# A change to a kernel

A Trainium2 kernel in raw Bass. Each change is traced through the code before it is run; then its result is given, and at the end why.

## The inputs

From the reference program:

~~~python
D_MODEL = 1024
BATCH = 1
SEQ = 512
DEPTH = 1
GRID_W = 64
CTX_LEN = 256
D_MIX = D_MODEL
D_REC = D_MIX // 2
D_ATT = D_MIX - D_REC
HEAD_DIM = 64
N_ATT_HEADS = D_ATT // HEAD_DIM
N_REC_BLOCKS = 8
REC_BLOCK = D_REC // N_REC_BLOCKS
CONV_W = 4
CONV_PAD_LEFT = 2
LRU_C = 8.0
WIN_ROWS = 8
WIN_COLS = 16
D_FF = 2816
N_MOD = 9
RES_W_FFN = 0.5
EPS = 1e-6
NEG_INF = -1e30
C_RG = D_REC
C_Q = 2 * D_REC
C_K = C_Q + D_ATT
C_V = C_K + D_ATT
D_IN = C_V + D_ATT
kernel_name = "hybrid_rglru_natten_macaron_dit_layer"
_drawn_inputs = setup_inputs
def setup_inputs(seed: int = 0) -> dict:
    key = jax.random.key(seed)
    ks = jax.random.split(key, 24)
    nrm = jax.random.normal
    f32 = jnp.float32
    lam_u = jax.random.uniform(ks[20], (DEPTH, 2, D_REC), f32, 0.9, 0.999)
    a0 = lam_u ** (1.0 / LRU_C)
    return {
        "x": nrm(ks[0], (BATCH, SEQ, D_MODEL), f32),
        "c": nrm(ks[1], (BATCH, D_MODEL), f32),
        "ctx": nrm(ks[2], (BATCH, CTX_LEN, D_MODEL), f32),
        "c_ctx": nrm(ks[3], (D_MODEL,), f32),
        "w_mod": nrm(ks[4], (DEPTH, D_MODEL, N_MOD * D_MODEL), f32) * D_MODEL ** -0.5,
        "b_mod": nrm(ks[5], (DEPTH, N_MOD * D_MODEL), f32) * 0.02,
        "norm_pre": 1.0 + 0.05 * nrm(ks[6], (DEPTH, 3, D_MODEL), f32),
        "norm_post": 1.0 + 0.05 * nrm(ks[7], (DEPTH, 3, D_MODEL), f32),
        "ffn1_w_gu": nrm(ks[8], (DEPTH, D_MODEL, 2 * D_FF), f32) * D_MODEL ** -0.5,
        "ffn1_w_down": nrm(ks[9], (DEPTH, D_FF, D_MODEL), f32) * D_FF ** -0.5,
        "ffn2_w_gu": nrm(ks[10], (DEPTH, D_MODEL, 2 * D_FF), f32) * D_MODEL ** -0.5,
        "ffn2_w_down": nrm(ks[11], (DEPTH, D_FF, D_MODEL), f32) * D_FF ** -0.5,
        "w_in": nrm(ks[12], (DEPTH, D_MODEL, D_IN), f32) * D_MODEL ** -0.5,
        "w_out": nrm(ks[13], (DEPTH, D_MIX, D_MODEL), f32) * D_MIX ** -0.5,
        "conv_w": nrm(ks[14], (DEPTH, CONV_W, D_REC), f32) * CONV_W ** -0.5,
        "conv_b": nrm(ks[15], (DEPTH, D_REC), f32) * 0.02,
        "lru_wa": nrm(ks[16], (DEPTH, 2, N_REC_BLOCKS, REC_BLOCK, REC_BLOCK), f32) * REC_BLOCK ** -0.5,
        "lru_ba": nrm(ks[17], (DEPTH, 2, D_REC), f32) * 0.02,
        "lru_wx": nrm(ks[18], (DEPTH, 2, N_REC_BLOCKS, REC_BLOCK, REC_BLOCK), f32) * REC_BLOCK ** -0.5,
        "lru_bx": nrm(ks[19], (DEPTH, 2, D_REC), f32) * 0.02,
        "lru_lambda": jnp.log(a0) - jnp.log1p(-a0),
        "na_rpb": nrm(ks[21], (DEPTH, N_ATT_HEADS, 2 * WIN_ROWS - 1, 2 * WIN_COLS - 1), f32) * 0.1,
    }
def setup_inputs(seed=0):
    import zlib
    import numpy as np
    out = dict(_drawn_inputs(seed))
    spreads = {}
    factors = {'conv_b': 3.67, 'lru_ba': 49.223, 'lru_bx': 8.0, 'na_rpb': 50.909}
    for name, (base, spread) in spreads.items():
        noise = np.random.default_rng([zlib.crc32(name.encode()), seed]).standard_normal(out[name].shape)
        drawn = base * np.exp(spread * noise) if base else spread * noise
        out[name] = __import__('jax').numpy.asarray(drawn.astype(out[name].dtype))
    for name, factor in factors.items():
        out[name] = (out[name] * factor).astype(out[name].dtype)
    return out
~~~

## The kernel

This version passes the check below. Parts that the changes do not touch are left out, as marked.

~~~python
from contextlib import ExitStack
import concourse.bass as bass
from concourse import mybir
F32 = mybir.dt.float32
F32R = mybir.dt.float32r
ALU = mybir.AluOpType
ACT = mybir.ActivationFunctionType
AX_X = mybir.AxisListType.X
P = 128
D = 1024
KC = D // P
HALF_D = D // 2
LAT, CTX = 512, 256
# ... lines 14 to 17 left out
FC = FF // P
PAIRS = FC // 2 - 1
# ... lines 20 to 25 left out
KCOLS = 32
# ... lines 27 to 39 left out
R_C, R_CC, R_BMOD, R_PRE, N_R1 = 0, 8, 16, 88, 112
# ... lines 41 to 46 left out
N_XKVQ, N_IN, N_OUT = 16, 20, 8
T_OUT = N_IN
N_MIX = T_OUT + N_OUT
MOD_GROUPS = 8
MOD_CHUNKS = 7 * KC // MOD_GROUPS
MOD_COLS = MOD_CHUNKS * P
GROUPS = [0, 3, 4, 2, 1]
# ... lines 54 to 69 left out
def known(v):
    return isinstance(v, int)
def build(nc, x, c, ctx_in, c_ctx, w_mod, b_mod, norm_pre, norm_post, w_gu1, w_dn1, w_gu2, w_dn2,
# ... lines 73 to 80 left out
    rpb_rows = nc.dram_tensor("rpb_rows", (ROWS, NH, ROWS, GRID_W), F32, kind="Internal").ap()
    rpb_full = nc.dram_tensor("rpb_full", (3, P, NH, LOCK), F32, kind="Internal").ap()
    with ExitStack() as ctx:
# ... lines 84 to 91 left out
        M_O = W_O + 3 * SLOTS * 4 * D
# ... lines 93 to 109 left out
        MRAW = at("MRAW", M_O + 18432, [P, 2, 2, MOD_COLS])
        MACC = at("MACC", M_O + 32768, [P, 2, MOD_COLS])
        MH = at("MH", M_O + 39936, [P, 2, MOD_COLS], F32R)
        ML = at("ML", M_O + 47104, [P, 2, MOD_COLS], F32R)
# ... lines 114 to 125 left out
        V = at("V", M_O + 42176, [P, HPAIRS, TOK])
# ... lines 127 to 133 left out
        def v_hi(j, cols):
            return HH[:, j, cols] if j < 8 else HL[:, j - 8, cols]
        def v_lo(j, cols):
            if j >= 8:
                return VCL[:, j - 8, cols]
            o = LAT * (j % 2)
            return (WH, WL)[j // 4][:, 4 + (j % 4) // 2, o + cols.start:o + cols.stop]
# ... lines 141 to 166 left out
        def small(name, shape, dt=F32):
# ... lines 168 to 172 left out
            assert base + so[0] <= 229344
            return t
        IDENT = small("IDENT", [P, P])
        MOD = small("MOD", [P, 72, 2])
        C1 = small("C1", [P, N_R1])
        C2 = small("C2", [P, N_R2])
        CS = small("CS", [P, KC, 2])
# ... lines 180 to 190 left out
        PS = ctx.enter_context(nc.psum_tensor("PS", [P, 8, 512], F32))
# ... lines 192 to 197 left out
        mod_in = [sem(f"mod_in{i}") for i in range(2)]
# ... lines 199 to 204 left out
        mrow_act, mrow_dve, mod01_turned, mod01_made, a_made, mod_own, mod_hi, mod_lo, mod_red, mod_made = (
            sem(n) for n in ("mrow_act", "mrow_dve", "mod01_turned", "mod01_made", "a_made", "mod_own", "mod_hi",
                             "mod_lo", "mod_red", "mod_made"))
# ... lines 208 to 213 left out
        y_ready, y_added, diag_made, grow_ps, grow_made, ysum, yg_pool, yg_dve, resid, onesr_set = (sem(n) for n in (
            "y_ready", "y_added", "diag_made", "grow_ps", "grow_made", "ysum", "yg_pool", "yg_dve", "resid",
            "onesr_set"))
# ... lines 217 to 224 left out
        PRE_T, POST_T = [NTT, NTT, NLT], [NTT, NLT, NLT]
# ... lines 226 to 233 left out
        def ffn_counts(n):
            ntok = TOK if n == 0 else LAT
            return ntok, 2 * ntok // P, n * (FC // 2), n * (PAIRS + 1) * 2 * NTT
        def added_before(n):
            return n * PAIRS * 2 * NTT
# ... lines 239 to 249 left out
        def _(sp):
            def load(s, u, src):
                if not known(u) or u > RAW[s]:
# ... lines 253 to 256 left out
                if len(src.shape) == 3:
                    dst = dst.rearrange("p (k n) -> p k n", n=src.shape[2])
                sp.dma_start(dst, src).then_inc(landed[s], 16)
            def ds(off, n):
                return slice(off, off + n) if known(off) else bass.ds(off, n)
            def at_cols(w, off, n):
                return col_range(w)[:, :, off:off + n] if known(off) else col_range(w)[:, :, bass.ds(off, n)]
            def mix_load(t):
                s, u = mix_use(t)
                if t < T_OUT:
                    src = at_cols(w_in, GROUPS[t // 4] * 512 + (t % 4) * P, P)
                else:
                    src = row_blocks(w_out)[t - T_OUT]
                load(s, u, src)
            def ffn_loads(n, w_gu, w_dn, uses, B, A, Dn):
                def up(slots, use, chunk):
                    for g in range(2):
                        load(slots[g], uses[slots[g]] + use, at_cols(w_gu, chunk * P + g * FF, P))
                def down(use, first):
                    for j in range(2):
                        r = first + j
                        src = row_blocks(w_dn)[r] if known(r) else \
                            row_blocks(w_dn)[bass.ds(r, 1)].rearrange("a p n -> p (a n)")
                        load(Dn[j], uses[Dn[j]] + use, src)
                def mod_load(i, q):
                    src = at_cols(w_mod, i * MOD_COLS + 2 * D, MOD_COLS)[:, 2 * q:2 * q + 2, :]
                    sp.dma_start(MRAW[:, q % 2, :, :], src).then_inc(mod_in[q % 2], 16)
# ... lines 284 to 291 left out
                def pair(i, last, mod=False, next_mod=False):
                    if not last:
                        up(B, i + 2, i * 2 + 4)
                    elif n == 0:
                        mix_load(0)
                        mix_load(1)
                    down(i + 1, i * 2 + 2)
                    if not last:
                        up(A, i + 2, i * 2 + 5)
                    elif n == 0:
                        mix_load(2)
                        mix_load(3)
                    if mod:
                        for q in (2, 3):
                            sp.wait_ge(mod_own, i * 16 + 4 * q - 4)
                            mod_load(i, q)
                        if next_mod:
                            for q in (0, 1):
                                sp.wait_ge(mod_own, i * 16 + 4 * q + 12)
                                mod_load(i + 1, q)
                    if mod:
                        spread_bias(i)
                first = MOD_GROUPS if n == 0 else 0
                if n == 0:
                    with sp.Fori(0, MOD_GROUPS - 1, 1) as i:
                        pair(i, False, True, True)
                    pair(MOD_GROUPS - 1, False, True)
                with sp.Fori(first, PAIRS - 1, 1) as i:
                    pair(i, False)
                pair(PAIRS - 1, True)
            def spread_bias(i):
                sp.wait_ge(rpb_put, 16 * ROWS)
                for v, first in ((0, 31), (1, 23), (2, 15)):
                    for e in range(QCOLS // MOD_GROUPS):
                        src = rpb_rows[:, :, :, ds(i * -2 + first - e, KCOLS)].rearrange("q h r x -> q (h r) x")
                        dst = rpb_full[v, ds(i * 16 + 8 * e, 8)].rearrange("q h (r x) -> q (h r) x", x=KCOLS)
                        sp.dma_start(dst, src).then_inc(rpb_spread, 16)
            sp.dma_start(R1[R_C:R_C + KC, :], c.rearrange("l (r p) -> (l r) p", p=P)).then_inc(c_in, 16)
            sp.dma_start(R1[R_CC:R_CC + KC, :], c_ctx.rearrange("(r p) -> r p", p=P)).then_inc(c_in, 16)
            for n in range(NM01):
                load(M01[n], M01[:n].count(M01[n]), row_blocks(w_mod)[n // 2][:, (n % 2) * D:(n % 2 + 1) * D])
            ffn_loads(0, w_gu1, w_dn1, U_FFN1, B1, A1, D1)
            sp.wait_ge(mod_red, MOD_GROUPS)
            for t in range(NTT):
                if t >= 2:
                    sp.wait_ge(resid, t - 1)
                sp.dma_start(XST[:, t % 2, :], x_t[t] if t < NLT else ctx_t[t - NLT]).then_inc(xst_in[t % 2], 16)
                if t == 1:
                    mix_load(4)
                    mix_load(5)
            sp.wait_ge(gw_zeroed, 1)
            for g, w in ((0, lru_wa), (1, lru_wx)):
                src = w.rearrange("l d (c two) i j -> (l two) i (d c) j", two=2)
# ... lines 345 to 358 stand in the diff
            sp.dma_start(BIASM, rpb_full[1].rearrange("p (a h) n -> p a (h n)", h=2)).then_inc(biasm_in, 16)
            sp.wait_ge(pv, NU // 2)
            for t in range(T_OUT + 2, N_MIX):
                mix_load(t)
            ffn_loads(1, w_gu2, w_dn2, U_FFN2, B2, A2, D2)
            for t in range(NLT):
                sp.wait_ge(resid, POST_N[2] + t + 1)
                sp.dma_start(out_t[t], YX[:, t, :]).then_inc(stored, 16)
            sp.wait_ge(stored, 16 * NLT)
        @block.scalar
        def _(act):
            def make_hi(s, u):
                act.wait_ge(landed[s], u * 16 + 16)
                if not (known(u) and u == 0):
                    act.wait_ge(used[s], u)
                nc.scalar.activation(WH[:, s, :], WR[:, s, :], ACT.Copy).then_inc(hi_made[s], 1)
            squares = []
            def square(src, junk, col, done):
                if squares:
                    act.wait_ge(squares[-1], squares.count(squares[-1]))
                squares.append(done)
                nc.scalar.activation(junk, src, ACT.Square, scale=D ** -0.5, accum_out=SS[:, col:col + 1]).then_inc(done, 1)
            def h_full(n):
                for k in range(KC):
# ... lines 383 to 388 left out
                        if PRE_T[n] == NTT:
                            act.wait_ge(h_lo_c, n * KC + k - 3)
                    m = 24 * n + k
                    ins = nc.scalar.activation(h32(n, k)[:, 0:LAT], PS[:, b, 0:LAT], ACT.Identity,
                                               bias=MOD[:, m, 0:1], scale=APRE[:, k, 0:1])
                    if PRE_T[n] == NTT:
                        ins = nc.scalar.activation(h32(n, k)[:, LAT:TOK], PS[:, b + 1, 0:CTX], ACT.Identity,
                                                   bias=MOD[:, m, 1:2], scale=APRE[:, k, 1:2])
                    ins.then_inc(h_32, 1)
            def ffn(n, uses, B, A, Dn):
                ntok, nj, cb, yb = ffn_counts(n)
                nh = len(token_halves(ntok))
                def silu(r, cnt, bank):
                    g = (A, B)[r][0]
                    act.wait_ge(used[g], cnt + uses[g] - cb)
                    if not (known(cnt) and cnt == 1):
                        act.wait_ge(a_lo[r], cnt - 1)
                    nc.scalar.activation(SG[:, r, 0:ntok].rearrange("p (h w) -> p h w", h=nh),
                                         PS[:, bank:bank + nh, 0:ntok // nh], ACT.Silu).then_inc(silu_made[r], 1)
                def high(r, cnt):
                    act.wait_ge(au_made[r], cnt)
                    nc.scalar.activation(AH[:, r, 0:ntok], SG[:, r, 0:ntok], ACT.Copy).then_inc(a_hi[r], 1)
                def tiles(slots, use):
# ... lines 412 to 426 stand in the diff
                    high(0, i + cb + 2)
                silu(1, cb + 1, 0)
                tiles(B, 1)
                tiles(Dn, 0)
                high(1, cb + 1)
                silu(0, cb + 1, 4)
                tiles(A, 1)
                high(0, cb + 1)
                if n == 0:
                    with act.Fori(0, MOD_GROUPS, 1) as i:
                        pair(i, True, True)
                with act.Fori(MOD_GROUPS if n == 0 else 0, PAIRS if n == 0 else PAIRS - 1, 1) as i:
                    pair(i, True)
                if n == 1:
                    pair(PAIRS - 1, False)
            def grow_out(n, dsts):
                act.wait_ge(grow_ps, n + 1)
                for dst, bank in dsts:
                    ins = nc.scalar.activation(dst.rearrange("p (a n) -> p a n", a=2), PS[:, bank:bank + 2, :], ACT.Copy)
                ins.then_inc(grow_made, 1)
            def post_squares(n):
                for t in range(POST_T[n] + (n < 2)):
                    if t < POST_T[n]:
                        if n == 1:
                            act.wait_ge(wo_done, t + 1)
                            src = PS[:, 2 * t:2 * t + 2, :].rearrange("p a n -> p (a n)")
                        else:
                            act.wait_ge(ysum, t + 1 + (NTT if n == 2 else 0))
                            src = y_acc(n // 2, t)
                        square(src, JUNK5[:, :] if n == 1 else JUNK[:, :], POST_C[n] + t, sq_post)
# ... lines 457 to 459 left out
            def load_rows(dst, r, n, src):
                act.dma_start(dst[r:r + n, :], src).then_inc(rows_in, 16)
# ... lines 462 to 468 left out
            nc.scalar.activation(CS[:, :, :].rearrange("p k a -> p a k"), PS[:, 3, 0:16].rearrange("p (a k) -> p a k", a=2),
                                 ACT.Silu).then_inc(cs_made, 1)
            load_rows(R1, R_BMOD, 72, rows128(b_mod))
# ... lines 472 to 475 left out
            for t in range(NTT):
                if t + 2 < NTT:
                    load_x(t + 2)
                r0, cnt, src = small_rows[t]
                load_rows(R2, r0, cnt, rows128(src))
# ... lines 481 to 483 left out
            nc.scalar.activation(MROW[0:2, 0:D].rearrange("p (a n) -> p a n", a=2), PS[0:2, 4:6, :],
                                 ACT.Copy).then_inc(mrow_act, 1)
# ... lines 486 to 490 left out
            nc.scalar.activation(ONESR[:, :], ONES[:, 0:2], ACT.Copy).then_inc(onesr_set, 1)
# ... lines 492 to 522 left out
            for n in range(N_IN):
                while t_hi <= n + 6 and t_hi < T_OUT + 2:
# ... lines 525 to 534 left out
            for j in range(10):
                act.wait_ge(vt, j + 1)
                nc.scalar.activation(v_hi(j, slice(0, LAT)), PS[:, j % 4, :], ACT.Copy).then_inc(vt_hi, 1)
            for j in range(RC):
                act.wait_ge(yr_f, j + 1)
                nc.scalar.activation(YRH[j], XR[:, j, 2:2 + LAT], ACT.Copy).then_inc(yr_hi, 1)
# ... lines 541 to 548 left out
            def probabilities(u):
# ... lines 550 to 552 left out
                nc.scalar.activation(PR[:, u % 2, :], PR[:, u % 2, :], ACT.Copy, scale=RDEN[:, c0:c0 + 1]).then_inc(p_made, 1)
            def transposed_hi(u):
# ... lines 555 to 557 left out
                nc.scalar.activation(PTH[:, u % 4, :], PS[:, 2 + u % 2, :], ACT.Copy).then_inc(pt_hi, 1)
            def output_hi(p):
                act.wait_ge(pv, NBLK * (p + 1))
                act.wait_ge(yr_lo, RC)
                for h in range(2):
                    ph = slice(DH * h, DH * h + DH)
                    ins = nc.scalar.activation(by_tokens(YAH, ph, p), heads_out(4 + 2 * (p % 2), ph, h), ACT.Copy)
# ... lines 565 to 577 left out
            for t in range(T_OUT + 2, N_MIX):
# ... lines 579 to 587 left out
        def _(pool):
# ... lines 589 to 593 left out
            def make_lo(s, u):
                pool.wait_ge(hi_made[s], u - RAW[s] + 1)
                nc.gpsimd.tensor_tensor(WL[:, s, :], WR[:, s, :], WH[:, s, :].bitcast(F32),
                                        ALU.subtract).then_inc(lo_made[s], 1)
            def rstd(col, t, ready, cnt, done):
                pool.wait_ge(ready, cnt)
                after_own(nc.gpsimd.tensor_scalar(MS[:, t:t + 1], SS[:, col:col + 1], EPS, None, ALU.add))
                nc.gpsimd.tensor_tensor(RS[:, col:col + 1], MS[:, t:t + 1], MHALF[:, :], ALU.pow).then_inc(done, 1)
            def diagonal_pre(n, t):
                rstd(PRE_C[n] + t, t, sq_pre, PRE_N[n] + t + 1, rstd_pre)
                pool.wait_ge(rstd_pre, PRE_N[n] + t + 1)
                r = RS[:, PRE_C[n] + t:PRE_C[n] + t + 1].broadcast_to([P, P])
                nc.gpsimd.tensor_tensor(dg(n)[:, t, :], IDENT[:, :], r, ALU.mult).then_inc(dg_made, 1)
            def h_low(n):
                for k in range(KC):
                    pool.wait_ge(h_hi, n * KC + k + 1)
                    nc.gpsimd.tensor_tensor(HL[:, k, LAT:TOK], h32(n, k)[:, LAT:TOK], HH[:, k, LAT:TOK].bitcast(F32),
                                            ALU.subtract).then_inc(h_lo_c, 1)
            def ffn(n, uses, B, A, Dn):
                def tiles(slots, use):
                    for s in slots:
                        make_lo(s, uses[s] + use)
# ... lines 616 to 618 left out
                with pool.Fori(0, PAIRS if n == 0 else PAIRS - 1, 1) as i:
# ... lines 620 to 622 left out
                if n == 1:
                    tiles(Dn, PAIRS)
            def post(n):
                for t in range(POST_T[n] + 1):
                    if n != 1 and t < POST_T[n] and t % 2 == 0:
# ... lines 628 to 632 left out
                        nc.gpsimd.tensor_tensor(YG[:, 0, :], y_acc(n // 2, t), GROW[:, 0 if t < NLT else 1, :],
                                                ALU.mult).then_inc(yg_pool, 1)
# ... lines 635 to 667 left out
            for t in range(6, T_OUT - 1):
# ... lines 669 to 682 left out
            def mask_bias(v, b):
                view = b.rearrange("p a (r x) -> p a r x", x=KCOLS)
                m = MASK[:, v, :].unsqueeze(1).unsqueeze(1).broadcast_to([P, view.shape[1], view.shape[2], KCOLS])
                nc.gpsimd.tensor_tensor(view, view, m, ALU.add).then_inc(bias_made, 1)
# ... lines 687 to 689 left out
            make_lo(*mix_use(T_OUT - 1))
            def heads(p):
# ... lines 692 to 694 left out
                else:
                    for s in ((4, 5), (0, 1))[e]:
                        pool.wait_ge(lo_made[s], mix_use((17, T_OUT - 1)[e])[1] - RAW[s] + 1)
# ... lines 698 to 700 left out
                nc.gpsimd.tensor_tensor(QL[e][:, :], Q[:, p, :], QH[e][:, :].bitcast(F32), ALU.subtract)
                nc.gpsimd.tensor_tensor(KL[e][:, :], K[:, p, :], KH[e][:, :].bitcast(F32), ALU.subtract).then_inc(qk_made, 1)
            pool.wait_ge(proj_out, N_XKVQ)
            heads(0)
            for t in range(T_OUT, T_OUT + 2):
# ... lines 706 to 709 left out
            for j in range(RC):
                pool.wait_ge(yr_hi, j + 1)
                nc.gpsimd.tensor_tensor(YRL[j], XR[:, j, 2:2 + LAT], YRH[j].bitcast(F32), ALU.subtract).then_inc(yr_lo, 1)
# ... lines 713 to 717 left out
            for t in range(T_OUT + 2, N_MIX):
# ... lines 719 to 728 left out
        def _(pe):
            def turn(n, chunks):
                last = PRE_T[n] - 1
# ... lines 732 to 739 left out
                for k in early:
# ... lines 741 to 744 left out
                    part(k, range(last - 1))
                for k in early:
                    part(k, [last - 1])
                for k in chunks:
                    if k >= 4:
                        pe.wait_ge(h_32, n * KC + k - 3)
                    part(k, [last] if k in early else range(last + 1)).then_inc(turned, 1)
            def project(s, halves, banks, wait_k=None):
                ins = None
                for k in range(KC):
                    if wait_k is not None:
                        pe.wait_ge(h_lo, wait_k + k + 1)
                        if wait_k < 2 * KC:
                            pe.wait_ge(h_lo_c, wait_k + k + 1)
                    wh, wl = WH[:, s, k * P:k * P + P], WL[:, s, k * P:k * P + P]
                    for w, h, first, last in ((wh, HH, True, False), (wh, HL, False, False), (wl, HH, False, True)):
                        for (j, sl, n), bank in zip(halves, banks):
                            ins = nc.tensor.matmul(PS[:, bank, 0:n], w, h[:, k, sl], start=(k == 0 and first),
                                                   stop=(k == KC - 1 and last))
                return ins
            def three(out_ps, lh, ll, rh, rl, first, last):
                nc.tensor.matmul(out_ps, lh, rh, start=first, stop=False)
                nc.tensor.matmul(out_ps, lh, rl, start=False, stop=False)
                return nc.tensor.matmul(out_ps, ll, rh, start=False, stop=last)
            def ffn(n, uses, B, A, Dn):
                ntok, nj, cb, yb = ffn_counts(n)
                ab = added_before(n)
                halves = token_halves(ntok)
                def up(r, use, bank, wait_k=None):
                    slots = (A, B)[r]
                    for g, s in enumerate(slots):
                        pe.wait_ge(lo_made[s], uses[s] - RAW[s] + use + 1)
                        if g == 1 and r == 0 and not known(use):
                            pe.wait_ge(y_added, (use - 1) * nj + ab + nj)
                        bk = bank + 2 * g
                        project(s, halves, [bk, bk + 1], wait_k if g == 0 else None).then_inc(used[s], 1)
                        if g == 0 and r == 0 and not known(use):
                            release_down((use - 1) * nj + yb + nj)
                def release_down(y_count):
                    pe.wait_ge(y_ready, y_count)
                    pe.nop().then_inc(used[Dn[1]], 1)
                def down_unit(j, use, bank):
                    t, half = j // 2, j % 2
                    tk = slice(t * P, t * P + P)
                    col = slice(half * HALF_D, half * HALF_D + HALF_D)
                    for q, r in ((0, 1), (1, 0)):
                        s = Dn[q]
                        ins = three(PS[:, bank, :], AH[:, r, tk], AL[:, r, tk], WH[:, s, col], WL[:, s, col],
                                    q == 0, q == 1)
                        if j == nj - 1:
                            if q == 0:
                                ins.then_inc(used[s], 1)
                    return ins
                pe.wait_ge(h_32, n * 2 * KC + KC)
                up(1, 0, 0, wait_k=2 * n * KC)
                up(0, 0, 4)
                if n == 0:
                    pe.wait_ge(onesr_set, 1)
                def pair(i, mod):
                    pe.wait_ge(au_made[1], i + cb + 1)
                    up(1, i + 1, 0)
                    for q in range(2):
                        pe.wait_ge(lo_made[Dn[q]], i + uses[Dn[q]] - RAW[Dn[q]] + 1)
# ... lines 808 to 814 stand in the diff
                                nc.tensor.matmul(PS[:, 7, c0:c0 + 2], MH[:, r, m * P:m * P + P], ONESR[:, :],
                                                 start=True, stop=False)
                                ins = nc.tensor.matmul(PS[:, 7, c0:c0 + 2], ML[:, r, m * P:m * P + P], ONESR[:, :],
                                                       start=False, stop=True)
# ... lines 819 to 825 stand in the diff
                        if mod and j == 0:
                            reduce_mod()
# ... lines 828 to 836 stand in the diff
                for q in range(2):
                    pe.wait_ge(lo_made[Dn[q]], uses[Dn[q]] - RAW[Dn[q]] + PAIRS + 1)
                for r in range(2):
                    pe.wait_ge(a_lo[r], cb + PAIRS + 1)
                for j in range(nj):
                    if j >= 4 and j % 2 == 0:
                        pe.wait_ge(ysum, n * NTT + j // 2 - 1)
                    down_unit(j, PAIRS, 4 + j % 4).then_inc(y_ready, 1)
                release_down(yb + nj * (PAIRS + 1))
            def grow(n, streams, bank, ones, diag, ones_count):
                pe.wait_ge(ones_set, ones_count)
                pe.wait_ge(diag_made, n + 1)
                for g in range(streams):
                    for k in range(KC):
                        b = bank + 2 * g + k // 4
                        ins = nc.tensor.matmul(PS[:, b, (k % 4) * P:(k % 4) * P + P], ones[:, :],
                                               diag[:, g, k, :], start=True, stop=True)
                ins.then_inc(grow_ps, 1)
            pe.wait_ge(ident_set, 1)
            pe.wait_ge(c_in, 32)
            nc.tensor.transpose(PS[:, 3, 0:2 * KC], R1[0:2 * KC, :], IDENT[0:2 * KC, 0:2 * KC]).then_inc(c_turned, 1)
            pe.wait_ge(cs_made, 1)
            for n in range(NM01):
                s = M01[n]
                pe.wait_ge(landed[s], 16 * M01[:n].count(s) + 16)
                for half in range(2):
                    ins = nc.tensor.matmul(PS[0:2, 4 + 2 * (n % 2) + half, :], CS[:, n // 2, :],
# ... lines 864 to 909 left out
            for j in range(10):
                if j >= 4:
                    pe.wait_ge(vt_lo, j - 3)
                for t in range(HPAIRS):
                    if j < 8:
                        k0 = ROWS * KSTART[j // 2] + P * (j % 2)
                        src = V[:, t, k0:k0 + P]
                    else:
                        src = V[:, t, LAT + (j - 8) * P:LAT + (j - 7) * P]
                    ins = nc.tensor.transpose(PS[:, j % 4, t * P:t * P + P], src, IDENT[:, :])
# ... lines 920 to 968 left out
            for k in range(4):
                s, u = mix_use(T_OUT + k)
# ... lines 971 to 981 left out
            for t in range(NLT):
                tk = slice(t * P, t * P + P)
                for half in range(2):
                    col = slice(half * HALF_D, half * HALF_D + HALF_D)
                    for k in range(4):
                        s, u = mix_use(T_OUT + 4 + k)
# ... lines 988 to 993 left out
            for k in range(4):
                pe.nop().then_inc(used[mix_use(T_OUT + 4 + k)[0]], 1)
# ... lines 996 to 998 left out
        def _(dve):
# ... lines 1000 to 1004 left out
            def a_columns(n):
                g = C1[:, R_PRE + KC * n:R_PRE + KC * n + KC].unsqueeze(2).broadcast_to([P, KC, 2])
                nc.vector.scalar_tensor_tensor(out=APRE[:, :, :], in0=MOD[:, 24 * n + 8:24 * n + 16, :], scalar=1.0,
                                               in1=g, op0=ALU.add, op1=ALU.mult).then_inc(a_made, 1)
            def diagonal(n, streams, diag, res_w):
                g = C2[:, R_POST + KC * n:R_POST + KC * n + KC].unsqueeze(2).broadcast_to([P, KC, 2])
                after_own(nc.vector.scalar_tensor_tensor(out=GCOL[:, :, :], in0=MOD[:, 24 * n + 16:24 * n + 24, :],
                                                         scalar=res_w, in1=g, op0=ALU.mult, op1=ALU.mult))
                for r in range(streams):
                    for k in range(KC):
                        ins = nc.vector.tensor_scalar(diag[:, r, k, :], IDENT[:, :], GCOL[:, k, r:r + 1], None, ALU.mult)
                ins.then_inc(diag_made, 1)
            def h_high(n):
                w = TOK if PRE_T[n] == NTT else LAT
                for k in range(KC + 1):
                    if k < KC:
                        dve.wait_ge(h_32, n * KC + k + 1)
                        nc.vector.tensor_copy(HH[:, k, 0:w], h32(n, k)[:, 0:w]).then_inc(h_hi, 1)
                    if k:
                        q = k - 1
                        dve.wait_ge(h_hi, n * KC + q + 1)
                        nc.vector.tensor_tensor(HL[:, q, 0:LAT], h32(n, q)[:, 0:LAT], HH[:, q, 0:LAT].bitcast(F32),
                                                ALU.subtract).then_inc(h_lo, 1)
            def ffn(n, uses, B, A):
                ntok, nj, cb, yb = ffn_counts(n)
                nh = len(token_halves(ntok))
                def times_u(r, cnt, bank):
                    dve.wait_ge(silu_made[r], cnt)
                    g = (A, B)[r][1]
                    dve.wait_ge(used[g], cnt + uses[g] - cb)
                    s = SG[:, r, 0:ntok].rearrange("p (h w) -> p h w", h=nh)
                    nc.vector.tensor_tensor(s, s, PS[:, bank:bank + nh, 0:ntok // nh], ALU.mult).then_inc(au_made[r], 1)
                    dve.wait_ge(a_hi[r], cnt)
                    nc.vector.tensor_tensor(AL[:, r, 0:ntok], SG[:, r, 0:ntok], AH[:, r, 0:ntok].bitcast(F32),
                                            ALU.subtract).then_inc(a_lo[r], 1)
# ... lines 1040 to 1085 stand in the diff
                def rest(q):
                    dve.wait_ge(rstd_post, POST_N[n] + q + 1)
                    c0 = POST_C[n] + q
                    if n == 1:
                        yg = YX[:, NLT + q % 2, :]
                        dve.wait_ge(yg_dve, yg_b + q + 1)
                    else:
                        yg = YG[:, q % 2, :]
                        if q % 2 == 0:
                            dve.wait_ge(yg_pool, yg_pb + q // 2 + 1)
                        else:
                            dve.wait_ge(yg_dve, yg_b + q // 2 + 1)
                    x0 = YX[:, q, :]
                    if n == 0:
                        dve.wait_ge(xst_in[q % 2], 16 * (q // 2 + 1))
                        x0 = XST[:, q % 2, :]
                    nc.vector.scalar_tensor_tensor(out=YX[:, q, :], in0=yg, scalar=RS[:, c0:c0 + 1], in1=x0, op0=ALU.mult,
                                                   op1=ALU.add).then_inc(resid, 1)
                yg_b, yg_pb = (0, NTT // 2, NTT // 2 + NLT)[n], (0, 0, NTT // 2)[n]
                for t in range(tiles):
                    if n == 1:
                        if t == 0:
                            dve.wait_ge(grow5_made, 1)
# ... lines 1109 to 1111 left out
                        nc.vector.tensor_tensor(YX[:, NLT + t % 2, :], PS[:, 2 * t:2 * t + 2, :].rearrange("p a n -> p (a n)"),
                                                GROW5[:, :], ALU.mult).then_inc(yg_dve, 1)
# ... lines 1114 to 1119 left out
                    nc.vector.tensor_tensor(y2, y2, PS[:, b:b + 2, :], ALU.add).then_inc(ysum, 1)
                    if t % 2 == 1:
# ... lines 1122 to 1126 left out
                        nc.vector.tensor_tensor(YG[:, 1, :], y, GROW[:, 0 if t < NLT else 1, :], ALU.mult).then_inc(yg_dve, 1)
# ... lines 1128 to 1134 left out
            nc.vector.tensor_copy(C1[:, :], PS[:, 2, 0:N_R1]).then_inc(c1_made, 1)
# ... lines 1136 to 1138 left out
            nc.vector.tensor_tensor(MOD[:, 0:2 * KC, :], PS[:, 4, 0:4 * KC].rearrange("p (m a) -> p m a", a=2),
                                    C1[:, R_BMOD:R_BMOD + 2 * KC].unsqueeze(2).broadcast_to([P, 2 * KC, 2]),
                                    ALU.add).then_inc(mod01_made, 1)
# ... lines 1142 to 1147 left out
            after_own(nc.vector.tensor_scalar(neg, lam, -1.0, None, ALU.mult))
            nc.vector.tensor_tensor(neg, neg, lam, ALU.max).then_inc(lam_abs, 1)
            dve.wait_ge(lam_exp, 1)
            after_own(nc.vector.tensor_scalar(s2, e, 2.0, None, ALU.add))
            after_own(nc.vector.reciprocal(s1, s2))
            after_own(nc.vector.tensor_tensor(s1, s1, e, ALU.mult))
            after_own(nc.vector.tensor_tensor(s2, s1, s1, ALU.mult))
            after_own(nc.vector.tensor_scalar(acc, s2, 1.0 / 19, None, ALU.mult))
            for d in (17, 15, 13, 11, 9, 7, 5, 3):
                after_own(nc.vector.scalar_tensor_tensor(out=acc, in0=acc, scalar=1.0 / d, in1=s2, op0=ALU.add, op1=ALU.mult))
            after_own(nc.vector.scalar_tensor_tensor(out=acc, in0=acc, scalar=1.0, in1=s1, op0=ALU.add, op1=ALU.mult))
            after_own(nc.vector.tensor_scalar(mn, lam, 0.0, LRU_C, ALU.min, ALU.mult))
            nc.vector.scalar_tensor_tensor(out=LOGC[:, :], in0=acc, scalar=-2.0 * LRU_C, in1=mn, op0=ALU.mult,
                                           op1=ALU.add).then_inc(logc_made, 1)
# ... lines 1162 to 1166 left out
            def project_out(n):
# ... lines 1168 to 1175 left out
                elif g == 3:
                    ins = nc.vector.tensor_scalar(Q[:, t, :].rearrange("p (c r) -> p r c", r=ROWS),
                                                  PS[:, b, :].rearrange("p (r c) -> p r c", r=ROWS), DH ** -0.5, None,
                                                  ALU.mult)
# ... lines 1180 to 1185 left out
            def conv(cc):
# ... lines 1187 to 1190 left out
                after_own(nc.vector.tensor_scalar(XC[:, :], XR[:, cc, 0:SCANW], w[0], C2[:, R_CB + cc:R_CB + cc + 1],
                                                  ALU.mult, ALU.add))
                for j in range(1, 4):
                    ins = nc.vector.scalar_tensor_tensor(out=XC[:, :], in0=XR[:, cc, j:j + SCANW], scalar=w[j],
                                                         in1=XC[:, :], op0=ALU.mult, op1=ALU.add)
# ... lines 1196 to 1198 left out
            def rec_unit(r):
# ... lines 1200 to 1204 left out
                after_own(nc.vector.tensor_tensor(r1, r1, XC[:, :], ALU.mult))
                dve.wait_ge(r_at, r + 1)
                after_own(nc.vector.tensor_tensor(u, a, a, ALU.mult))
                nc.vector.scalar_tensor_tensor(out=u, in0=u, scalar=1.0, in1=T3[:, :], op0=ALU.add,
                                               op1=ALU.mult).then_inc(om_made, 1)
                dve.wait_ge(root, r + 1)
                after_own(nc.vector.tensor_tensor(u, u, r1, ALU.mult))
# ... lines 1212 to 1214 left out
                last = CTX0 + (CTX - 1 if d == 0 else 0)
                after_own(nc.vector.tensor_tensor_scan(part(hs, CTX0, CTX), part(a, CTX0, CTX), part(u, CTX0, CTX), 0.0,
                                                       ALU.mult, ALU.add))
                if d == 0:
                    nc.vector.tensor_tensor_scan(y, a[:, 0:LAT], u[:, 0:LAT], hs[:, last:last + 1],
                                                 ALU.mult, ALU.add).then_inc(scanned, 1)
                else:
                    after_own(nc.vector.tensor_tensor_scan(part(hs, 0, LAT), part(a, 0, LAT), part(u, 0, LAT),
                                                           hs[:, last:last + 1], ALU.mult, ALU.add))
                    dve.wait_ge(scanned, r)
                    nc.vector.tensor_tensor(y, y, hs[:, 0:LAT], ALU.add).then_inc(scanned, 1)
# ... lines 1226 to 1238 left out
            for j in range(RC):
                y = XR[:, j, 2:2 + LAT]
                dve.wait_ge(gelu_out, j + 1)
                nc.vector.tensor_tensor(y, y, GR[:, j, :], ALU.mult).then_inc(yr_f, 1)
            for j in range(10):
                if j == 8:
                    s, u = mix_use(T_OUT)
                    dve.wait_ge(lo_made[s], u - RAW[s] + 1)
                dve.wait_ge(vt_hi, j + 1)
                nc.vector.tensor_tensor(v_lo(j, slice(0, LAT)), PS[:, j % 4, :], v_hi(j, slice(0, LAT)).bitcast(F32),
                                        ALU.subtract).then_inc(vt_lo, 1)
            dve.wait_ge(bias_made, 3)
            def row_max(u):
# ... lines 1252 to 1258 left out
                nc.vector.tensor_tensor(s, s, bias.rearrange("p (r x) -> p x r", r=ROWS), ALU.add).then_inc(biased, 1)
# ... lines 1260 to 1262 left out
            def transposed_lo(u):
                dve.wait_ge(pt_hi, u + 1)
                nc.vector.tensor_tensor(PTL[:, u % 4, :], PS[:, 2 + u % 2, :], PTH[:, u % 4, :].bitcast(F32),
                                        ALU.subtract).then_inc(pt_lo, 1)
# ... lines 1267 to 1270 left out
            def output_lo(p):
                dve.wait_ge(ya_hi, p + 1)
                dve.wait_ge(grow5_made, 1)
                for h in range(2):
                    ph = slice(DH * h, DH * h + DH)
                    ins = nc.vector.tensor_tensor(by_tokens(YAL, ph, p), heads_out(4 + 2 * (p % 2), ph, h),
                                                  by_tokens(YAH, ph, p).bitcast(F32), ALU.subtract)
# ... lines 1278 to 1312 left out
~~~

## The check

Each version is built for the chip and then run in the instruction-level simulator with its race detector on. The run must end, and the outputs must be finite and agree with the reference within bounds. A version can fail by a data race, a semaphore race, a deadlock, NaN or inf, wrong values, a read of memory that it has not written, or a refusal by the build. The simulator fills memory that was never written with NaN and refuses most reads of bytes that still belong to an earlier tile.

## Change 1, to the kernel above

~~~diff
--- before.py
+++ after.py
@@ -345,14 +345,14 @@
                 for h in range(2):
                     dst = GW[DH * h:DH * h + DH, g].rearrange("p d c n -> p (d c) n")[:, :, DH * h:DH * h + DH]
                     sp.dma_start(dst, src[h]).then_inc(gw_in, 16)
-            for t in range(6, 17):
+            for t in range(6, T_OUT):
                 mix_load(t)
             s, u = mix_use(11)
             sp.wait_ge(used[s], u + 1)
             sp.wait_ge(rpb_spread, 16 * 3 * QCOLS)
             sp.dma_start(BIAS0, rpb_full[0]).then_inc(bias_in, 16)
             sp.dma_start(BIAS3, rpb_full[2]).then_inc(bias_in, 16)
-            for t in range(17, T_OUT + 2):
+            for t in range(T_OUT, T_OUT + 2):
                 mix_load(t)
             s, u = mix_use(N_IN - 1)
             sp.wait_ge(used[s], u + 1)
@@ -412,15 +412,15 @@
                     for s in slots:
                         make_hi(s, uses[s] + use)
                 def pair(i, whole, mod=False):
-                    if mod:
-                        act.wait_ge(mod_own, i * 16 + 16)
-                        nc.scalar.activation(MH[:, :, :], MACC[:, :, :], ACT.Copy).then_inc(mod_hi, 1)
                     silu(1, i + cb + 2, 0)
                     if whole:
                         tiles(B, i + 2)
                     act.wait_ge(y_ready, i * nj + yb + nj)
                     high(1, i + cb + 2)
                     tiles(Dn, i + 1)
+                    if mod:
+                        act.wait_ge(mod_own, i * 16 + 16)
+                        nc.scalar.activation(MH[:, :, :], MACC[:, :, :], ACT.Copy).then_inc(mod_hi, 1)
                     silu(0, i + cb + 2, 4)
                     if whole:
                         tiles(A, i + 2)
@@ -808,7 +808,7 @@
                     for r in range(2):
                         pe.wait_ge(a_lo[r], i + cb + 1)
                     def reduce_mod():
-                        pe.wait_ge(mod_lo, i + 1)
+                        pe.wait_ge(mod_lo, i)
                         for m in range(MOD_CHUNKS):
                             for r in range(2):
                                 c0 = 4 * m + 2 * r
@@ -819,7 +819,7 @@
                         ins.then_inc(mod_red, 1)
                     for j in range(nj):
                         if mod and j == 3:
-                            pe.wait_ge(mod_made, i + 1)
+                            pe.wait_ge(mod_made, i)
                         if j >= 4:
                             pe.wait_ge(y_added, i * nj + ab + j - 3)
                         down_unit(j, i, 4 + j % 4).then_inc(y_ready, 1)
@@ -828,9 +828,10 @@
                     pe.wait_ge(y_added, i * nj + ab + nj - 2)
                     up(0, i + 1, 4)
                 if n == 0:
-                    with pe.Fori(0, MOD_GROUPS, 1) as i:
+                    pair(0, False)
+                    with pe.Fori(1, MOD_GROUPS + 1, 1) as i:
                         pair(i, True)
-                with pe.Fori(MOD_GROUPS if n == 0 else 0, PAIRS, 1) as i:
+                with pe.Fori(MOD_GROUPS + 1 if n == 0 else 0, PAIRS, 1) as i:
                     pair(i, False)
                 pe.wait_ge(au_made[1], cb + PAIRS + 1)
                 grow(2 * n, 2 if n == 0 else 1, 0, ONES, DIAG if n == 0 else DIAG2, (1, 3)[n])
@@ -1040,46 +1041,55 @@
                 times_u(1, cb + 1, 2)
                 times_u(0, cb + 1, 6)
                 dve.wait_ge(y_zeroed, n + 1)
-                def pair(i, mod=False, last=False):
+                def mod_products(i, blocks):
+                    for k in blocks:
+                        if k % 2 == 0:
+                            dve.wait_ge(mod_in[(k // 2) % 2], i * 32 + 16 * (k // 4) + 16)
+                        for r in range(2):
+                            src = MRAW[:, (k // 2) % 2, k % 2, :]
+                            if k == 0:
+                                ins = nc.vector.tensor_scalar(MACC[:, r, :], src, CS[:, 0, r:r + 1], None, ALU.mult)
+                            else:
+                                dve.wait_ge(mod_own, i * 16 + 2 * k + r - 1)
+                                ins = nc.vector.scalar_tensor_tensor(
+                                    out=MACC[:, r, :], in0=src, scalar=CS[:, k, r:r + 1], in1=MACC[:, r, :],
+                                    op0=ALU.mult, op1=ALU.add)
+                            ins.then_inc(mod_own, 1)
+                def pair(i, mod=False, reduced=False, last=False):
                     if mod:
-                        for k in range(KC):
-                            if k % 2 == 0:
-                                dve.wait_ge(mod_in[(k // 2) % 2], i * 32 + 16 * (k // 4) + 16)
-                            for r in range(2):
-                                src = MRAW[:, (k // 2) % 2, k % 2, :]
-                                if k == 0:
-                                    ins = nc.vector.tensor_scalar(MACC[:, r, :], src, CS[:, 0, r:r + 1], None, ALU.mult)
-                                else:
-                                    dve.wait_ge(mod_own, i * 16 + 2 * k + r - 1)
-                                    ins = nc.vector.scalar_tensor_tensor(
-                                        out=MACC[:, r, :], in0=src, scalar=CS[:, k, r:r + 1], in1=MACC[:, r, :],
-                                        op0=ALU.mult, op1=ALU.add)
-                                ins.then_inc(mod_own, 1)
-                        dve.wait_ge(mod_hi, i + 1)
-                        nc.vector.tensor_tensor(ML[:, :, :], MACC[:, :, :], MH[:, :, :].bitcast(F32),
-                                                ALU.subtract).then_inc(mod_lo, 1)
-                        dve.wait_ge(mod_lo, i + 1)
-                        dve.wait_ge(mod_red, i + 1)
-                        bm = C1[:, bass.ds(i * MOD_CHUNKS + 16 + R_BMOD, MOD_CHUNKS)].unsqueeze(2).broadcast_to([P, MOD_CHUNKS, 2])
-                        nc.vector.tensor_tensor(MOD[:, bass.ds(i * MOD_CHUNKS + 16, MOD_CHUNKS), :],
-                                                PS[:, 7, 0:4 * MOD_CHUNKS].rearrange("p (m r a) -> p m r a", r=2, a=2)[:, :, :, 0], bm,
-                                                ALU.add).then_inc(mod_made, 1)
+                        mod_products(i, range(KC // 2))
+                    if reduced:
+                        dve.wait_ge(mod_red, i)
+                        cols = bass.ds(i * MOD_CHUNKS + 16 - MOD_CHUNKS, MOD_CHUNKS)
+                        bm = C1[:, bass.ds(i * MOD_CHUNKS + 16 + R_BMOD - MOD_CHUNKS, MOD_CHUNKS)]
+                        nc.vector.tensor_tensor(MOD[:, cols, :],
+                                                PS[:, 7, 0:4 * MOD_CHUNKS].rearrange("p (m r a) -> p m r a", r=2, a=2)[:, :, :, 0],
+                                                bm.unsqueeze(2).broadcast_to([P, MOD_CHUNKS, 2]), ALU.add).then_inc(mod_made, 1)
                     for j in range(nj):
                         dve.wait_ge(y_ready, i * nj + yb + j + 1)
                         y = y_acc(n, j // 2)[:, HALF_D * (j % 2):HALF_D * (j % 2) + HALF_D]
                         nc.vector.tensor_tensor(y, y, PS[:, 4 + j % 4, :], ALU.add).then_inc(y_added, 1)
                     times_u(1, i + cb + 2, 2)
+                    if mod:
+                        mod_products(i, range(KC // 2, KC))
+                        dve.wait_ge(mod_hi, i + 1)
+                        nc.vector.tensor_tensor(ML[:, :, :], MACC[:, :, :], MH[:, :, :].bitcast(F32),
+                                                ALU.subtract).then_inc(mod_lo, 1)
+                        dve.wait_ge(mod_lo, i + 1)
                     if last:
                         dve.wait_ge(mod_made, MOD_GROUPS)
                         diagonal(0, 2, DIAG, 0.5)
                     times_u(0, i + cb + 2, 6)
+                assert MOD_GROUPS == PAIRS - 2
                 if n == 0:
-                    with dve.Fori(0, MOD_GROUPS, 1) as i:
-                        pair(i, True)
-                with dve.Fori(MOD_GROUPS if n == 0 else 0, PAIRS - 1 if n == 0 else PAIRS, 1) as i:
-                    pair(i)
-                if n == 0:
-                    pair(PAIRS - 1, False, True)
+                    pair(0, mod=True)
+                    with dve.Fori(1, MOD_GROUPS, 1) as i:
+                        pair(i, mod=True, reduced=True)
+                    pair(MOD_GROUPS, reduced=True)
+                    pair(PAIRS - 1, last=True)
+                else:
+                    with dve.Fori(0, PAIRS, 1) as i:
+                        pair(i)
             def post(n):
                 tiles = POST_T[n]
                 yb = {0: PAIRS * 2 * NTT, 2: (PAIRS + 1) * 2 * NTT + PAIRS * 2 * NLT}.get(n)
~~~

### Trace

**Step 1. The hunks in order.**
- SP hunk: T_OUT = N_IN = 20, so mix tiles 17, 18 and 19 now load before the BIAS0 and BIAS3 DMAs. It touches WR slots, `landed` and `bias_in`.
- ACT hunk: the MACC to MH copy moves from the head of `pair` to after `tiles(Dn, i + 1)`. It touches `mod_own` and `mod_hi`.
- PE hunk a: `reduce_mod` waits `mod_lo` >= i, and unit j == 3 waits `mod_made` >= i. It touches PS bank 7, MH and ML.
- PE hunk b: `pair(0, False)` is now a plain call, followed by Fori(1, 9) with mod and then Fori(9, 10). For n == 1 the loop stays Fori(0, 10).
- DVE hunk: the products are split into k 0..3 and k 4..7. The MOD add for group i-1 moves into pair i. Pairs 0 and 8 become plain calls, as pair 9 already was.

Constants: FF = 2816, so FC = 22 and PAIRS = 22/2 - 1 = 10. MOD_GROUPS = 8 and MOD_CHUNKS = 56/8 = 7. The new assert 8 == 10 - 2 holds. For n == 0, ntok = 768, nj = 12, cb = 0, yb = 0 and ab = 0.

**Step 2. SP loads 17 to 19.** Could one of these loads wait on something that needs the bias? A load of a reused slot waits on earlier work of that slot; the wait itself is in left-out lines 253 to 256. The Pool makes lo for 6..18 in `for t in range(6, T_OUT - 1)`, and `make_lo(*mix_use(T_OUT - 1))` for tile 19 comes later. Loading 19 needs only the slot's earlier tile. Where BIAS0 lies is left out, but both orders write the same bytes with the same later waits on tiles. Nothing printed shows a cycle here.

**Step 3. MACC, MH and ML over the trips.** On trip 0, DVE does k = 0..3, giving `mod_own` 1..8. For k = 1, r = 0 the wait is 0 + 2 - 1 = 1, which is the k = 0, r = 0 write. For k = 4, r = 0 it waits 7, which k = 3, r = 0 gave. On trip 4, k = 0 overwrites MACC. The previous trip ended with `dve.wait_ge(mod_hi, i + 1)` and `dve.wait_ge(mod_lo, i + 1)`, so both readers of MACC are done.

MH of group i overwrites MH of group i-1. ACT first waits `y_ready` >= 12i + 12. PE issues `reduce_mod` after unit 0 and before units 1..11, and the Trainium skill's TensorE page says matmuls complete in program order, so the reduction has read MH. ML is rewritten only after `dve.wait_ge(mod_red, i)`. All three buffers are ordered.

**Step 4. MRAW and SP waits.** SP in pair i waits `mod_own` 16i + 4 and 16i + 8 for q = 2, 3; both counts come from the first DVE half. For the next group it waits 16i + 12 and 16i + 16, from the second half. Does SP hold back a load that DVE's second half needs? In SP's pair, `up(B, i + 2)`, `down(i + 1)` and `up(A, i + 2)` come before those waits. ACT's new wait on `mod_own` 16i + 16 follows `high(1, i + cb + 2)`, which is what DVE's `times_u(1, ...)` needs before its second half. No cycle arises from this placement.

**Step 5. Bank 7 and MOD indices.** PE pair i (1..8) waits `a_lo[r]` >= i + 1, so DVE's gate reads of banks 6 and 7 are past. It then reduces into bank 7. DVE waits `mod_red` >= i and reads the bank, and unit 3 waits `mod_made` >= i. At i = 1, MOD columns start at 7 + 16 - 7 = 16; at i = 8 they start at 65 and end at 72, the tensor's limit. The operand stays fp32 with one PSUM input. Sound.

**Step 6. The plain call on PE.** `known(v)` is `isinstance(v, int)`. What tests it in PE's `up`? Two places: `if g == 1 and r == 0 and not known(use): pe.wait_ge(y_added, ...)` and `if g == 0 and r == 0 and not known(use): release_down(...)`. Before the change every `pair` ran under Fori, so `use = i + 1` was a register value and only the prologue `up(0, 0, 4)` skipped them. Now `pair(0, False)` calls `up(0, 1, 4)` with the integer 1. Both are skipped for pair 0.

**Step 7. What the lost release does.** `release_down` is the only printed increment of `used[Dn[1]]` in the FFN, because `down_unit` increments only for `q == 0`, which is Dn[0]. With D = uses[Dn[1]], the count after pair 0 stays D instead of reaching D + 1.

On trip 0, ACT executes `tiles(Dn, i + 1)`, which is `make_hi(Dn[1], D + 1)`. Here `i` is ACT's Fori register, so `not (known(u) and u == 0)` is true and `act.wait_ge(used[s], u)` asks for D + 1. Who could give it later? The next release sits in PE pair 1, inside `up(0, 2, 4)`. Before that, PE pair 1 waits `pe.wait_ge(lo_made[Dn[q]], i + uses[Dn[q]] - RAW[Dn[q]] + 1)` with i = 1, q = 1. That is the lo tile of use 1. The Pool makes it only after `pool.wait_ge(hi_made[s], ...)`, the very activation ACT has not issued. So ACT waits on PE, PE on Pool and Pool on ACT. The cycle closes on every schedule.

Could a surplus on `used[Dn[1]]` from the earlier raw M01 uses hide it? Those increments are in left-out lines, but the passing waits count each earlier use once, and a surplus would let ACT overwrite WH before PE's last read of it.

**Step 8. What the lost y_added wait does.** In pair 0, `up(0, 1, 4)` follows a wait of `y_added` >= 12 - 2 = 10. The g = 1 projection writes banks 6 and 7, while DVE's adds for units 10 and 11 read banks 6 and 7. Its other wait, `lo_made[A[1]]`, concerns a tile made in the prologue, so nothing printed orders those adds before the write. By time, the g = 0 projection of 48 matmuls stands between them, so actual overlap is only possible. It is a real missing order, beside the certain stall.

**Step 9. Other plain calls.** DVE's `pair(0, mod=True)`, `pair(8, reduced=True)` and `pair(9, last=True)` contain no `known` test in printed lines. `times_u` waits with integers just as well. The final `dve.wait_ge(mod_made, MOD_GROUPS)` would see 8 after pair 8. For n == 1 the PE loop still starts in a Fori, so release stays intact there.

**Step 10. Weighing.** The rotation of the modulation work itself is consistent. Peeling PE pair 0 turns its `use` into an integer and drops pair 0's increment of `used[Dn[1]]`, so ACT's first `make_hi` for Dn[1] use 1 should never start. That stall is met on every schedule and ranks above the possible race on banks 6 and 7, which a strict detector might name earlier. The forecast is a deadlock in the first FFN.

Verdict before the run: it deadlocks (chance of passing: 3 in 100).

### Result

The version failed with a data race.

~~~text
PsumBankConflict: PSUM bank conflict (core 0): PE WRITE(PS) and the earlier DVE READ(PS) both use PSUM bank 6, partitions 0-31, and nothing orders them: the earlier instruction is DVE instruction #62 and engine PE is only synchronized with DVE instructions through #61.
Prior Instruction I-5801 : DVE TensorTensor wait:S[y_ready]>=11 out=[dt.float32@YX_49_set+5120:[[6144, 128], [1, 512]]] in=[dt.float32@YX_49_set+5120:[[6144, 128], [1, 512]], dt.float32@PS_set+3072:[[4096, 128], [1, 512]]] op=AluOpType.add  update:S[y_added]++1
Current Instruction I-2580 :  PE Matmult wait:S[lo_made1]>=2 out=[dt.float32@PS_set+3072:[[4096, 128], [1, 384]]] in=[dt.float32r@HH_50_set:[[6144, 128], [1, 384]], dt.float32r@WH_53_set+1024:[[6144, 128], [1, 128]]] start_tensor_calc=True stop_tensor_calc=False tile_size=(128, 128) tile_position=(0, 0) 
~~~

## Trying a fix

Step 8 holds: DVE #62, waiting y_ready>=11, is unit 10's add reading bank 6; PE knows DVE only through #61, unit 9. The matmul waiting lo_made1>=2 belongs to `up(0, 1, 4)`. The guards must skip only use 0, which also restores step 7's release.

~~~diff
--- before.py
+++ after.py
@@ -775,9 +775,9 @@
                     for g, s in enumerate(slots):
                         pe.wait_ge(lo_made[s], uses[s] - RAW[s] + use + 1)
-                        if g == 1 and r == 0 and not known(use):
+                        if g == 1 and r == 0 and not (known(use) and use == 0):
                             pe.wait_ge(y_added, (use - 1) * nj + ab + nj)
                         bk = bank + 2 * g
                         project(s, halves, [bk, bk + 1], wait_k if g == 0 else None).then_inc(used[s], 1)
-                        if g == 0 and r == 0 and not known(use):
+                        if g == 0 and r == 0 and not (known(use) and use == 0):
                             release_down((use - 1) * nj + yb + nj)
                 def release_down(y_count):
~~~

For use 1 the first guard now waits `y_added` >= 12 before banks 6 and 7 are written, and the second waits `y_ready` >= 12 and raises `used[Dn[1]]` once. The prologue still skips both, and the trips of `Fori(1, 9)` keep their counts. DVE's twelve adds precede its gate products, so no new cycle arises. The remaining risk is the earlier loading of tiles 17 to 19, whose slot and bias addresses are partly left out. Chance of passing: 85 in 100.

The patched version passed the check.

The run confirms the guards: both faults are cured, with the two orders that the kernel had before the change and no more. Every hunk of the change stays. What is given up is only the unordered g = 1 projection beside the adds of units 10 and 11. The forecast's concern about tiles 17 to 19, resting on left-out lines, did not show, though no run tested that hunk alone. The patched version was not run on a chip. The printed lines show no other guard to mend.

## Why change 1 failed

The deciding rule is the check's own: two engines that touch one PSUM bank in the same 32 partitions need an order between them. Here the matmul would also overwrite the very sums that unit 10's add reads. The Trainium skill's PSUM page adds that simultaneous access to one bank and quadrant raises an error and can return wrong data. Before the change every `pair` on PE ran under `Fori`, so `known(use)` was false and both guarded lines were emitted.

On a chip 48 matmuls of the g = 0 projection precede the write, so overlap is unlikely, though nothing forbids it. The same guard also drops the release, and by the printed waits that would hang a chip (not run).

The trace in hindsight. Steps 6 and 8 held the real cause and the exact pair: "DVE's adds for units 10 and 11 read banks 6 and 7". The mistake is the ranking in Step 10, which put "the possible race" below the stall and forecast a deadlock. Step 8 had rightly called it "a real missing order". The check asks for an order, so the missing wait is as certain as the stall.

The code also shows which is met first. ACT would stick at `make_hi` for use 1 of Dn[1]. PE's `up(0, 1, 4)` needs the A tiles of use 1, which the prologue's `tiles(A, 1)` supplies. The work before it needs the B tiles of use 1, from `tiles(B, 1)`, and the Dn tiles of use 0, from `tiles(Dn, 0)`. PE therefore reaches the bank 6 write even with ACT stuck there, while the cycle closes only at PE pair 1.

The deadlock of Step 7 follows from the printed waits, but no run showed it, since the race stopped the first.

To carry over. When a trip is peeled out of a hardware loop, evaluate every `known(...)` guard with the new integer and list the waits and increments that vanish. Where a race and a stall both follow, see which instruction the blocked engines can still reach; a race detector needs a missing order, not an overlap in time.
